# A change to a kernel

A Trainium2 kernel in raw Bass. Each change is traced through the code before it is run; then its result is given, and at the end why.

## The inputs

From the reference program:

~~~python
D_MODEL = 1024
BATCH = 1
SEQ = 1024
DEPTH = 1
CHUNK = 64
QBLOCK = 128
EPS = 1e-6
GLA_HEADS = 4
GLA_DK = 64
GLA_DV = 128
GLA_GATE_RANK = 16
GLA_GATE_NORMALIZER = 16.0
GLA_LOG_GATE_MIN = -1.0
MLA_HEADS = 8
MLA_Q_RANK = 256
MLA_KV_RANK = 128
MLA_NOPE = 64
MLA_ROPE = 32
MLA_V = 64
ROPE_BASE = 10000.0
GLA_QK_W = GLA_HEADS * GLA_DK
GLA_V_W = GLA_HEADS * GLA_DV
D_PROJ = 2 * GLA_QK_W + 2 * GLA_V_W + GLA_GATE_RANK + MLA_Q_RANK + MLA_KV_RANK + MLA_ROPE
D_MIX = GLA_V_W + MLA_HEADS * MLA_V
D_FF = 4 * D_MODEL
kernel_name = 'hymba_gla_mla_sqrelu_chunk_causal'
_drawn_inputs = setup_inputs
def setup_inputs(seed: int = 0) -> dict:
    key = jax.random.key(seed)
    ks = jax.random.split(key, 20)
    f32 = jnp.float32
    def w(k, shape, fan_in):
        return jax.random.normal(k, shape, f32) * fan_in ** -0.5
    def gain(k, shape):
        return 1.0 + 0.05 * jax.random.normal(k, shape, f32)
    x = jax.random.normal(ks[0], (BATCH, SEQ, D_MODEL), f32)
    offset = jax.random.randint(ks[1], (BATCH, 1), 0, 64, dtype=jnp.int32) * CHUNK
    positions = (offset + jnp.arange(SEQ, dtype=jnp.int32)[None, :]).astype(jnp.int32)
    return {
        'x': x,
        'positions': positions,
        'attn_norm': gain(ks[2], (DEPTH, D_MODEL)),
        'w_in': w(ks[3], (DEPTH, D_MODEL, D_PROJ), D_MODEL),
        'w_gate_up': w(ks[4], (DEPTH, GLA_GATE_RANK, GLA_QK_W), GLA_GATE_RANK),
        'b_gate': 0.1 * jax.random.normal(ks[5], (DEPTH, GLA_QK_W), f32),
        'gla_out_norm': gain(ks[6], (DEPTH, GLA_DV)),
        'q_a_norm': gain(ks[7], (DEPTH, MLA_Q_RANK)),
        'w_uq': w(ks[8], (DEPTH, MLA_Q_RANK, MLA_HEADS * (MLA_NOPE + MLA_ROPE)), MLA_Q_RANK),
        'kv_a_norm': gain(ks[9], (DEPTH, MLA_KV_RANK)),
        'w_ukv': w(ks[10], (DEPTH, MLA_KV_RANK, MLA_HEADS * (MLA_NOPE + MLA_V)), MLA_KV_RANK),
        'q_head_norm': gain(ks[11], (DEPTH, MLA_NOPE + MLA_ROPE)),
        'k_head_norm': gain(ks[12], (DEPTH, MLA_NOPE + MLA_ROPE)),
        'w_out': w(ks[13], (DEPTH, D_MIX, D_MODEL), D_MIX),
        'mlp_norm': gain(ks[14], (DEPTH, D_MODEL)),
        'w_up': w(ks[15], (DEPTH, D_MODEL, D_FF), D_MODEL),
        'w_down': w(ks[16], (DEPTH, D_FF, D_MODEL), D_FF),
    }
def setup_inputs(seed=0):
    import zlib
    import numpy as np
    out = dict(_drawn_inputs(seed))
    spreads = {}
    factors = {'b_gate': 15.71,
     'q_a_norm': 8.0,
     'kv_a_norm': 7.91,
     'q_head_norm': 8.0,
     'k_head_norm': 8.0,
     'w_gate_up': 7.217,
     'gla_out_norm': 8.0,
     'mlp_norm': 4.596}
    for name, (base, spread) in spreads.items():
        noise = np.random.default_rng([zlib.crc32(name.encode()), seed]).standard_normal(out[name].shape)
        drawn = base * np.exp(spread * noise) if base else spread * noise
        out[name] = jnp.asarray(drawn.astype(out[name].dtype))
    for name, factor in factors.items():
        out[name] = (out[name] * factor).astype(out[name].dtype)
    return out
~~~

## The kernel

This version passes the check below. Parts that the changes do not touch are left out, as marked.

~~~python
from contextlib import ExitStack
import concourse.bass as bass
from concourse import mybir
F32 = mybir.dt.float32
F32R = mybir.dt.float32r
I32 = mybir.dt.int32
ALU = mybir.AluOpType
ACT = mybir.ActivationFunctionType
AX = mybir.AxisListType
P = 128
T, D, FF = 1024, 1024, 4096
NB = T // P
KT = D // P
W = 512
NH = D // W
EPS = 1e-6
CHUNK = 64
GH, GDK, GDV, GR = 4, 64, 128, 16
GT = GH * GDK // P
GATE_NORM, LOG_GATE_MIN = 16.0, -1.0
MH, QR, KVR, NOPE, ROPE, MV = 8, 256, 128, 64, 32, 64
DQK = NOPE + ROPE
# ... lines 23 to 29 left out
RING = 4
SLICES = 10
FT = W // P
IN_GROUPS, OUT_GROUPS = 4, NH
UG = FF // W
UP_RING = 3
UW = W // 2
KP = KT // 2
# ... lines 38 to 47 left out
D_STEPS = PAIRS * len(PASSES)
# ... lines 49 to 51 left out
TWO_PI = 6.283185307179586
TWO_PI_A = 6.28125
# ... lines 54 to 59 stand in the diff
    x_d = x[0].rearrange("(b p) d -> b p d", p=P)
    out_d = out[0].rearrange("(b p) d -> b p d", p=P)
# ... lines 62 to 66 left out
    with ctx:
        ctx.enter_context(nc.allow_non_contiguous_dma(reason="gains and positions of a few KB, laid by partition"))
        def sem(name):
            return ctx.enter_context(nc.semaphore(name))
        base = -(-nc.sbuf_base // 64) * 64
        KB = 1024
        def at(name, shape, offset, dt=F32):
            return nc.alloc_sbuf_tensor_at(name, shape, dt, offset=base + offset)
        A, B, X, E, RAW, GB, C = 0, 64 * KB, 128 * KB, 160 * KB, 192 * KB, 200 * KB, 204 * KB
        a_hi = at("a_hi", [P, 2, KT, W], A, F32R)
        a_lo = at("a_lo", [P, 2, KT, W], A + 32 * KB, F32R)
        raw = at("raw", [P, RING, W], RAW)
        x0 = at("x0", [P, NB, D], X)
        gain = at("gain", [P, D], GB)
        wi_hi = at("wi_hi", [P, SLICES, W], B, F32R)
# ... lines 82 to 89 stand in the diff
        freq = at("freq", [P, HALF], 118 * KB)
        m_qk = at("m_qk", [P, 2, 2 * MH, DQK], 128 * KB)
        m_sq = at("m_sq", [P, 2 * MH, DQK], 140 * KB)
        m_rc = at("m_rc", [P, 2 * MH, 2, HALF], 158 * KB)
# ... lines 94 to 100 stand in the diff
        z_stage = at("z_stage", [P, 2, W], 170 * KB)
        zm = at("zm", [P, NB, ZM], 174 * KB)
        tanh_g = at("tanh_g", [P, W], 188 * KB)
        junk = at("junk", [P, QR], 118 * KB + 512)
        gqk = at("gqk", [P, 2, DQK], GB)
        gn = at("gn", [P, GDV], GB + 768)
        wgate = at("wgate", [GR, GH * GDK], GB + 1280)
# ... lines 108 to 130 left out
        up_raw = [at(f"up_raw{n}", [P, KT, UW], offset) for n, offset in enumerate((120 * KB, RAW, 64 * KB, 72 * KB))]
# ... lines 132 to 167 left out
        bg = small("bg", [P, GT])
        ga = small("ga", [P, 3])
# ... lines 170 to 182 left out
        ps = ctx.enter_context(nc.psum_tensor("ps", [P, 8, W], F32))
        def bank4(n, parts=P):
            return ps[0:parts, n, :].rearrange("p (h c) -> p h c", c=P)
        def a_block(tile, k, b):
            return tile[:, b // 4, k, b % 4 * P:(b % 4 + 1) * P]
        x_in = [sem(f"x_in{b}") for b in range(NB)]
        raw_in = [sem(f"raw_in{s}") for s in range(RING)]
# ... lines 190 to 196 stand in the diff
        gqk_ready = sem("gqk_ready")
        rope_arg, rope_ready = sem("rope_arg"), sem("rope_ready")
        slice_free = sem("slice_free")
        qkT_ready, qkT_out, gateT_ready, gateT_out = sem("qkT_ready"), sem("qkT_out"), sem("gateT_ready"), sem("gateT_out")
        logit_ready, logit_out, softplus_ready = sem("logit_ready"), sem("logit_out"), sem("softplus_ready")
# ... lines 202 to 206 left out
        ogT_ready, g_mix_hi, g_mix_lo, cum_ready = sem("ogT_ready"), sem("g_mix_hi"), sem("g_mix_lo"), sem("cum_ready")
        qf_ready = sem("qf_ready")
        c_ss_ready, c_rs_ready, c_ready = sem("c_ss_ready"), sem("c_rs_ready"), sem("c_ready")
        cT_ready, cT_out, qkv_ready, qkv_out = sem("cT_ready"), sem("cT_out"), sem("qkv_ready"), sem("qkv_out")
# ... lines 211 to 216 left out
        pn_ready = sem("pn_ready")
        pT_ready, pT_out, pT_out2, pv_done = sem("pT_ready"), sem("pT_out"), sem("pT_out2"), sem("pv_done")
# ... lines 219 to 232 stand in the diff
        block = ctx.enter_context(nc.Block())
        IDENT, FREQ, ONES = 1, 2, 3
        def raw_value(q, k):
# ... lines 236 to 241 stand in the diff
        UP_ORDER = ([(g, product) for g in range(2) for product in (P1, P2)]
                    + [(g, product) for g in range(UG) for product in range(7) if g >= 2 or product >= P5])
# ... lines 244 to 253 left out
            return (6 if g == 1 and product in (P1, P2) else BANK_OF[product]) + i
        ALL_T = 4 * NB // 2
# ... lines 256 to 262 stand in the diff
                    P7: two[:, 0:KP, :], P3: one[:, KP:KT, :], P4: two[:, KP:KT, :]}[product]
        def up_factor(product):
# ... lines 265 to 267 left out
            half, ks = {P1: (0, slice(0, KP)), P2: (0, slice(KP, KT)), P5: (1, slice(0, KP)), P3: (1, slice(KP, KT))}[product]
            return a_hi[:, half, ks, :], a_lo[:, half, ks, :]
        def t_place(n, b):
            cols = slice((b - NB // 2) * P, (b - NB // 2 + 1) * P)
# ... lines 272 to 279 left out
        def raw_right(t):
            return {P5: 2, P1: 1, P7: 2, P6: 1, P2: 1, P3: 2, P4: 0}[pass_of(t)]
        LEFT_STEPS = [t for t in range(D_STEPS) if raw_left(t)]
        RIGHT_STEPS = [t for t in range(D_STEPS) if raw_right(t)]
        def left_landed(t):
            n = LEFT_STEPS.index(t)
# ... lines 286 to 292 stand in the diff
        def right_raw(t, n):
            return r_raw[:, RIGHT_STEPS.index(t) % 4, n, :]
        def right_source(t):
            f = t % PAIRS
            return t_all[f // 4][:, f % 4, :] if pass_of(t) in (P5, P6, P4) else right_raw(t, 0)
# ... lines 298 to 305 left out
        def row_tile(q, k):
            return OUT_ORDER[k] if IN_GROUPS <= q < Q_UP else k
        START = [6, 8, 11, 13, 16, 18, 20, 22]
        LATENT_SUMS, LATENTS, LATENTS_T, HEADS, HEAD_SUMS, HEAD_NORMS = -1, 0, 1, 2, 3, 4
        HEADS_T_AT = [at_step + (6 if b < NB // 2 else 5) for b, at_step in enumerate(START)]
        def prep(s, stage):
# ... lines 312 to 318 stand in the diff
        BEHIND = 3
# ... lines 320 to 341 left out
        @block.sync
# ... lines 343 to 349 stand in the diff
                    piece(0, k, w_in_d[k, :, C_MLA:C_MLA + MLA_W])
                    sp.dma_start(raw[:, k % RING, MLA_W:ZM],
                                 w_in_d[k, :, C_GATE:C_GATE + GR]).then_inc(raw_in[k % RING], 16)
# ... lines 353 to 358 left out
            def queries(u):
                if u >= 2:
                    sp.wait_ge(s_ready, UNIT * (u - 1))
                p, half = divmod(u, 2)
# ... lines 363 to 375 left out
            def stores(s):
# ... lines 377 to 386 left out
                if b is not None:
                    blk = slice(b * P, (b + 1) * P)
                    sp.wait_ge(qT_out, b + 1)
                    sp.dma_start(q_d[:, :, blk].rearrange("h d t -> d h t"), q_stage[:, :, :]).then_inc(q_stored, 16)
                    sp.wait_ge(kT_out, b + 1)
                    sp.dma_start(k_d[:, :, blk].rearrange("h d t -> d h t"), k_stage[:, :, :]).then_inc(k_stored, 16)
                if s == HEADS_T_AT[-1]:
# ... lines 394 to 398 left out
                    for n in range(2):
                        half = slice(n * NB // 2, (n + 1) * NB // 2)
                        sp.dma_start(m_v[:, half, :], v_d[half].rearrange("b p n -> p b n")).then_inc(v_in[n], 16)
                    queries(1)
            for q in range(IN_GROUPS):
# ... lines 404 to 406 left out
                if q == 0:
                    sp.wait_ge(alo_done, 2 * NB)
                    sp.dma_start(m_uq[:, :, :], w_uq[0].rearrange("(k p) n -> p k n", p=P)).then_inc(mla_w_in, 16)
                    sp.dma_start(m_ukv[:, :], w_ukv[0]).then_inc(mla_w_in, 16)
# ... lines 411 to 438 left out
            def up_load(g, half):
                tile, landed, _ = up_buffer(g, half)
                sp.dma_start(tile[:, :, :], w_up_d[2 * g + half]).then_inc(landed, 16)
            sp.wait_ge(z_ready, NB * (IN_GROUPS + 1))
# ... lines 443 to 469 left out
            def w_tile(f, k, n):
                return w_down_d[2 * f + k, :, n * W:(n + 1) * W]
            def down_load(t):
                product, f = pass_of(t), t % PAIRS
                if product == P5:
                    if f >= 4:
                        sp.wait_ge(dlhi_done, t - 3)
                    if f in (4, 8, 12):
                        sp.wait_ge(part_ready, 2 * (turn_of(UG - 1, (P6, P7, P4)[f // 4 - 1]) + 1))
                    if f % 2 == 0 and f >= 10:
                        all_stored(f // 2 + 1)
                    sp.dma_start(s_all[f // 4][:, f % 4, :], h_d[HS1, f]).then_inc(s1_in[f % 4], 16)
                if raw_left(t):
# ... lines 483 to 487 left out
                    if product == P1 and f == 0:
                        for k in range(2):
                            sp.wait_ge(keep_stored[k], 16 * UG // 2)
                    sp.dma_start(l_raw[:, n % 4, :], h_d[kind, f]).then_inc(l_in[n % 4], 16)
                if raw_right(t):
                    n = RIGHT_STEPS.index(t)
                    if n >= 4:
                        sp.wait_ge(drlo_done, RIGHT_STEPS[n - 4] + 1)
# ... lines 496 to 502 stand in the diff
                    hidden_stores(max(g, 1), (0, 1))
                if g + 2 < UG:
# ... lines 505 to 510 left out
            sp.wait_ge(ulo_done, turn_of(UG - 2, P4) + 1)
# ... lines 512 to 514 left out
            sp.wait_ge(ulo_done, turn_of(UG - 1, P3) + 1)
# ... lines 516 to 530 left out
            def result_out(half, n, last_pass):
                for k in range(4):
                    b, cols = 4 * half + k, slice(n * W, (n + 1) * W)
                    sp.wait_ge(y_out, 4 * PASS[last_pass] + k + 1)
                    sp.dma_start(out_d[b, :, cols], xs[:, XPOS[b], cols]).then_inc(stored, 16)
# ... lines 536 to 545 left out
        def _(pool):
            steps = [0]
            def step(ins):
                steps[0] += 1
                ins.then_inc(pool_step, 1)
                pool.wait_ge(pool_step, steps[0])
# ... lines 552 to 554 left out
            def low_part(q, k):
                pool.wait_ge(whi_done, KT * q + k + 1)
                pool.tensor_tensor(w_lo[q % 2][:, row_tile(q, k), :], raw[:, k % RING, :], w_hi[q % 2][:, row_tile(q, k), :].bitcast(F32),
                                   ALU.subtract).then_inc(wlo_done, 1)
            def in_low_part(q, k):
                width = ZM if q == 0 else W
                n = KT * q + k
                pool.wait_ge(whi_done, n + 1)
                pool.tensor_tensor(wi_lo[:, n % SLICES, 0:width], raw[:, k % RING, 0:width],
                                   wi_hi[:, n % SLICES, 0:width].bitcast(F32), ALU.subtract).then_inc(wlo_done, 1)
# ... lines 565 to 575 left out
            pool.dma_start(bg[:, :], b_gate[0].rearrange("(t p) -> p t", p=P)).then_inc(consts_in, 16)
            x_rstd(2)
            pool.dma_start(ga[:, 0:2], q_a_norm[0].rearrange("(t p) -> p t", p=P)).then_inc(consts_in, 16)
            pool.dma_start(ga[:, 2:3], kv_a_norm[0].rearrange("(t p) -> p t", p=P)).then_inc(consts_in, 16)
# ... lines 580 to 587 left out
            pool.memset(ones[:, :], 1.0).then_inc(const_ready, 1)
# ... lines 589 to 593 left out
            def behind(s):
                if s == NB - 1:
                    pool.wait_ge(phase_in, 64)
                    pool.tensor_scalar(gqk[:, 0, :], gqk[:, 0, :], SCALE, None, ALU.mult).then_inc(gqk_ready, 1)
# ... lines 598 to 602 left out
                if b is not None:
# ... lines 604 to 608 left out
                    pool.tensor_copy(m_qk[:, b % 2, MH:2 * MH, NOPE:DQK],
                                     zm[:, b, QR + KVR:MLA_W].unsqueeze(1).broadcast_to([P, MH, ROPE])).then_inc(kpe_ready, 1)
                b = prep(s, HEAD_SUMS)
                if b is not None:
                    pool.wait_ge(h_ss_ready, b + 1)
                    rsqrt(h_rs[:, :], h_ss[:, :], 1.0, h_rs_ready)
            pool.wait_ge(wlo_done, KT)
            for q in range(IN_GROUPS):
# ... lines 617 to 623 stand in the diff
            pool.memset(state[:, :, :, :], 0.0).then_inc(sc_zero, 1)
            def decays(c):
                pool.wait_ge(qkT_out, c + 1)
                pool.wait_ge(g_exp, 4 * c + 3)
                pool.tensor_tensor(g_ke[:, c % 2, :, :], g_ke[:, c % 2, :, :], g_k[:, c % 2, :, :],
                                   ALU.mult).then_inc(ke_ready, 1)
                pool.wait_ge(g_exp, 4 * c + 4)
                pool.tensor_tensor(g_qf[:, c % 2, :, :], g_qf[:, c % 2, :, :], g_q[:, c % 2, :, :],
                                   ALU.mult).then_inc(qf_ready, 1)
# ... lines 633 to 635 left out
            def normalize(i):
# ... lines 637 to 639 left out
                pool.tensor_scalar(rows, rows, m_rden[:, i % NB:i % NB + 1], 1.0, ALU.mult, ALU.mult).then_inc(pn_ready, 1)
# ... lines 641 to 656 left out
            def t_low(pos, which):
                b = XORD[pos]
                for n in which:
# ... lines 660 to 662 left out
                    pool.tensor_tensor(lo, t_new[n][:, :, :], hi.bitcast(F32), ALU.subtract).then_inc(tlo_done, 1)
            def up_low(g, product):
                n = turn_of(g, product)
                pool.wait_ge(uhi_done, n + 1)
                pool.tensor_tensor(ua_lo[n % UP_RING][:, :, :], up_source(g, product), ua_hi[n % UP_RING][:, :, :].bitcast(F32),
                                   ALU.subtract).then_inc(ulo_done, 1)
# ... lines 669 to 683 left out
            for t in range(D_STEPS):
                pool.wait_ge(dlhi_done, t + 1)
                pool.tensor_tensor(slot(dl_lo, t), left_source(t), slot(dl_hi, t).bitcast(F32),
                                   ALU.subtract).then_inc(dllo_done, 1)
        @block.scalar
        def _(act):
            steps = [0]
            def step(ins):
                steps[0] += 1
                ins.then_inc(act_step, 1)
                act.wait_ge(act_step, steps[0])
            def copy(dst, src, scale=1.0):
                return act.activation(dst, src, ACT.Copy, scale=scale)
            def in_high_part(q, k):
                width = ZM if q == 0 else W
                n = KT * q + k
                act.wait_ge(raw_in[k % RING], raw_value(q, k))
# ... lines 701 to 706 left out
                copy(wi_hi[:, n % SLICES, 0:width], raw[:, k % RING, 0:width]).then_inc(whi_done, 1)
            def high_part(q, k):
                act.wait_ge(raw_in[k % RING], raw_value(q, k))
                copy(w_hi[q % 2][:, row_tile(q, k), :], raw[:, k % RING, :]).then_inc(whi_done, 1)
# ... lines 711 to 718 left out
            def norm_hi(r, b):
                for j in range(2):
                    n = 2 * (NB * r + b) + j
                    act.wait_ge(xT_ready, n + 1)
                    copy(a_block(a_hi, slice(4 * j, 4 * j + 4), b), bank4(4 + j)).then_inc(ahi_done, 1)
# ... lines 724 to 728 left out
            def behind(s):
                b = heads_T(s)
                if b is not None:
# ... lines 732 to 735 left out
                    copy(q_stage[:, 4:8, :], bank4(5, DQK)).then_inc(qT_out, 1)
# ... lines 737 to 744 left out
                b = prep(s, LATENTS_T)
                if b is not None:
                    if b == 0:
                        act.wait_ge(alo_done, 2 * NB)
# ... lines 749 to 755 stand in the diff
                    for i in range(2):
                        copy(zgateT[:, i * W:(i + 1) * W], ps[0:GR, 5 + i, :]).then_inc(gateT_out, 1)
                b = prep(s, HEADS)
                if b is not None:
# ... lines 760 to 775 left out
                    act.activation(m_sq[:, :, :], qk, ACT.Square, scale=float(DQK) ** -0.5).then_inc(sq_ready, 1)
                if s == NB:
                    act.wait_ge(rope_arg, 1)
                    act.activation(sin[:, :, :], sin[:, :, :], ACT.Sin).then_inc(rope_ready, 1)
# ... lines 780 to 786 stand in the diff
            x_load(1)
            x_square(0)
# ... lines 789 to 796 left out
            for b in range(NB):
# ... lines 798 to 804 left out
                    for k in range(2):
                        in_high_part(1, k)
# ... lines 807 to 812 stand in the diff
                    if q == 2:
                        act.wait_ge(z_ready, NB * q + b + 1)
                        if b >= 1:
                            act.wait_ge(z_out, NB * q + b)
                        act.activation(tanh_g[:, :], ps[:, (NB * q + b) % 3, :], ACT.Tanh, scale=0.5).then_inc(tanh_ready, 1)
                    if q + 1 < IN_GROUPS and b in (0, NB - 1):
# ... lines 819 to 821 left out
            def gla_exps(c):
# ... lines 823 to 826 left out
                copy(g_k[:, c % 2, :, :], bank4(7)[:, GT:2 * GT, :]).then_inc(qkT_out, 1)
# ... lines 828 to 836 left out
            def gla_mix_hi(c):
                act.wait_ge(ogT_ready, c + 1)
                copy(a_block(a_hi, slice(0, GH), c), bank4(7)).then_inc(g_mix_hi, 1)
            def gla(c, n):
                if n == 2 and c >= 1:
                    gla_mix_hi(c - 1)
                if n == 4 and c + 1 < NB:
                    act.wait_ge(keT_ready, c + 1)
                    act.wait_ge(sc_ready, 2 * c + 2)
                    copy(ke_tok[:, c, :], ps[:, 7, 2 * P:4 * P]).then_inc(keT_out, 1)
# ... lines 847 to 861 left out
            def pT_copy(i):
                if by_scalar(i):
# ... lines 864 to 866 left out
                    copy(m_pT[:, i % 3, 0:n, :], bank4(bank)[:, 0:n, :]).then_inc(pT_out, 1)
            def mla_mix_hi(p, half):
                act.wait_ge(pv_done, 8 * p + 4 * half + 4)
                copy(a_hi[:, half, GH + p, :], ps[:, 6, :]).then_inc(m_mix_hi, 1)
# ... lines 871 to 897 left out
            def x_high(pos):
                b = XORD[pos]
                for j in range(2):
                    half = slice(KP * j, KP * j + KP)
# ... lines 902 to 978 left out
            for t in range(D_STEPS):
# ... lines 980 to 998 left out
                copy(slot(dr_hi, t), right_source(t)).then_inc(drhi_done, 1)
        @block.vector
        def _(dve):
            steps = [0]
            def step(ins):
                steps[0] += 1
                ins.then_inc(dve_step, 1)
                dve.wait_ge(dve_step, steps[0])
            def stt(out_, in0, scalar, in1, op0, op1):
                return dve.scalar_tensor_tensor(out=out_, in0=in0, scalar=scalar, in1=in1, op0=op0, op1=op1)
            def norm_x(r, b, src, dst):
                dve.wait_ge(rstd_ready, NB * r + b + 1)
                stt(dst, src[:, b, :], rstd[:, r, b:b + 1], gain[:, :], ALU.mult, ALU.mult).then_inc(xn_ready, 1)
            def norm_lo(r, b):
                for j in range(2):
# ... lines 1014 to 1016 left out
                    dve.tensor_tensor(a_block(a_lo, four, b), bank4(4 + j),
                                      a_block(a_hi, four, b).bitcast(F32), ALU.subtract).then_inc(alo_done, 1)
# ... lines 1019 to 1038 left out
            def tile_out(s):
# ... lines 1040 to 1049 left out
                elif q == 2:
                    dve.wait_ge(phase_in, 64)
                    dve.wait_ge(tanh_ready, b + 1)
                    step(stt(z_stage[:, n % 2, :], tanh_g[:, :], 1.0, tile, ALU.add, ALU.mult))
# ... lines 1054 to 1060 stand in the diff
                dve.wait_ge(h_rs_ready, b + 1)
                step(dve.tensor_tensor(qk, qk, h_rs[:, :].unsqueeze(2).broadcast_to([P, 2 * MH, DQK]), ALU.mult))
                dve.wait_ge(gqk_ready, 1)
                for i in range(2):
                    part = qk[:, i * MH:(i + 1) * MH, :]
                    last = dve.tensor_tensor(part, part, gqk[:, i, :].unsqueeze(1).broadcast_to([P, MH, DQK]), ALU.mult)
# ... lines 1067 to 1070 left out
                s = sin[:, b, :].unsqueeze(1).unsqueeze(1).broadcast_to([P, 2 * MH, 2, HALF])
                dve.tensor_tensor(m_rc[:, :, :, :], pair, c, ALU.mult)
                step(dve.tensor_tensor(m_rs[:, :, :, :], pair, s, ALU.mult))
                dve.tensor_tensor(pair[:, :, 0, :], m_rc[:, :, 0, :], m_rs[:, :, 1, :], ALU.subtract)
                dve.tensor_tensor(pair[:, :, 1, :], m_rs[:, :, 0, :], m_rc[:, :, 1, :], ALU.add).then_inc(qk_ready, 1)
            def gate_sums(t):
# ... lines 1077 to 1087 stand in the diff
                if b is not None:
                    dve.wait_ge(headT_ready, 2 * b + 2)
                    if b >= 1:
                        dve.wait_ge(k_stored, 16 * b)
                    dve.tensor_copy(k_stage[:, 0:4, :], bank4(6, DQK))
                    dve.tensor_copy(k_stage[:, 4:8, :], bank4(7, DQK)).then_inc(kT_out, 1)
                b = prep(s, LATENTS)
                if b is not None:
                    dve.wait_ge(c_rs_ready, b + 1)
                    dve.tensor_scalar(zm[:, b, 0:QR], zm[:, b, 0:QR], c_rs[:, b, 0:1], None, ALU.mult)
                    dve.tensor_scalar(zm[:, b, QR:QR + KVR], zm[:, b, QR:QR + KVR], c_rs[:, b, 1:2], None,
                                      ALU.mult).then_inc(c_ready, 1)
                if s == LOGITS:
# ... lines 1101 to 1110 stand in the diff
                    if b >= 1:
                        dve.wait_ge(h_rs_ready, b)
                    dve.tensor_reduce(h_ss[:, :], m_sq[:, :, :], AX.X, ALU.add).then_inc(h_ss_ready, 1)
                b = prep(s, HEAD_NORMS)
                if b is not None:
                    head_norms(b)
            def first_low_part(k):
# ... lines 1118 to 1123 stand in the diff
                first_low_part(k)
            norm_lo(0, 0)
            norm_x(0, 1, x0, x0[:, 1, :])
            for k in range(RING, KT):
                first_low_part(k)
            for b in range(NB):
                if b + 2 < NB:
# ... lines 1131 to 1143 stand in the diff
                cum = g_cum[:, :, c * P:(c + 1) * P]
                if c >= 2:
                    dve.wait_ge(o_ready, c - 1)
                dve.tensor_tensor(g_qs[:, c % 2, :, :], cum, cum[:, :, CHUNK - 1:CHUNK].broadcast_to([P, GT, P]),
                                  ALU.subtract).then_inc(from_mid, 1)
                dve.tensor_tensor(g_ke[:, c % 2, :, :], cum[:, :, P - 1:P].broadcast_to([P, GT, P]), cum,
                                  ALU.subtract).then_inc(to_last, 1)
            def gla_decayed(c):
                dve.wait_ge(qkT_out, c + 1)
                dve.wait_ge(g_exp, 4 * c + 2)
                dve.tensor_tensor(g_qs[:, c % 2, :, :], g_qs[:, c % 2, :, :], g_q[:, c % 2, :, :], ALU.mult).then_inc(qs_ready, 1)
                dve.tensor_tensor(g_ks[:, c % 2, :, :], g_ks[:, c % 2, :, :], g_k[:, c % 2, :, :], ALU.mult).then_inc(qs_ready, 1)
            def gla_mask(c, odd):
# ... lines 1157 to 1161 left out
                dve.copy_predicated(sc[:, odd::2, :], causal[:, :].unsqueeze(1).broadcast_to([P, GT, P]),
                                    bank4(7)[:, 0:GT, :]).then_inc(sc_ready, 1)
# ... lines 1164 to 1177 left out
            def gla_sums(c):
# ... lines 1179 to 1181 left out
                dve.tensor_reduce(g_ss[:, :], osq[:, :, :], AX.X, ALU.add).then_inc(g_ss_ready, 1)
# ... lines 1183 to 1190 left out
            def gla_lo(c):
                heads = slice(0, GH)
                dve.wait_ge(g_mix_hi, c + 1)
                dve.tensor_tensor(a_block(a_lo, heads, c), bank4(7), a_block(a_hi, heads, c).bitcast(F32),
                                  ALU.subtract).then_inc(g_mix_lo, 1)
# ... lines 1196 to 1419 left out
            def down_low(t):
                dve.wait_ge(drhi_done, t + 1)
                tt(slot(dr_lo, t), right_source(t), slot(dr_hi, t).bitcast(F32), ALU.subtract).then_inc(drlo_done, 1)
# ... lines 1423 to 1450 left out
        def _(pe):
            def mm(dst, lhsT, rhs, start, stop, onto=False):
                return pe.matmul(dst, lhsT, rhs, start=start, stop=stop, skip_group_check=onto)
            def split_product(dst, hi, lo, rhs_hi, rhs_lo, first, last, onto=False):
                mm(dst, hi, rhs_hi, first, False, onto)
                mm(dst, hi, rhs_lo, False, False, onto)
                return mm(dst, lo, rhs_hi, False, last, onto)
# ... lines 1458 to 1466 left out
            def in_project(q, b, between=None):
# ... lines 1468 to 1471 left out
                for k in range(KT):
# ... lines 1473 to 1479 stand in the diff
                    if b == NB - 1 and k < KT - 1:
                        last.then_inc(slice_free, 1)
                last.then_inc(z_ready, 1)
            def project(q, pos, between=None):
                n = NB * q + pos
                b = pos if q == IN_GROUPS else XORD[pos]
# ... lines 1486 to 1488 left out
                for k in range(KT):
                    if between is not None and k == KT - 2:
                        between()
                    tile = row_tile(q, k)
                    if q == IN_GROUPS and tile == 0:
                        pe.wait_ge(g_mix_lo, b + 1)
# ... lines 1495 to 1501 stand in the diff
            def behind(s):
                b = heads_T(s)
                if b is not None:
                    pe.wait_ge(qk_ready, b + 1)
                    pe.wait_ge(qkv_out, min(b + 2, NB))
                    if b == 0:
                        pe.wait_ge(logit_out, 4)
# ... lines 1509 to 1511 left out
                    for i in range(2 * MH):
                        last = pe.transpose(bank4(4 + i // 4, DQK)[:, i % 4, :], m_qk[:, b % 2, i, :], ident[:, :])
                        if i % MH == MH - 1:
                            last.then_inc(headT_ready, 1)
                b = prep(s, LATENTS_T)
# ... lines 1517 to 1543 stand in the diff
                    pe.wait_ge(qkv_out, 1)
                    for b in range(NB):
                        last = pe.transpose(bank4(5 + b // 4, GR)[:, b % 4, :], zm[:, b, MLA_W:ZM], ident[:, :])
                    last.then_inc(gateT_ready, 1)
                if s == LOGITS:
# ... lines 1549 to 1618 left out
            def scores(i):
                h, b = STEPS[i]
                nk = (b + 1) * P
                before = before_in_banks(i)
# ... lines 1623 to 1629 stand in the diff
                    u = i // UNIT
                    pe.wait_ge(q_in[u % 2], 16 * (u // 2 + 1))
                    pe.wait_ge(k_in[u // 2 % 2], 32 * (u // 4 + 1))
                for c in range(0, nk, W):
                    n = min(W, nk - c)
                    last = mm(scores_at(i)[:, c:c + n], m_qT[i // UNIT % 2][:, h % 2, b % 4 * P:(b % 4 + 1) * P],
# ... lines 1636 to 1740 left out
            def up_product(g, product):
                n = turn_of(g, product)
                xh, xl = up_factor(product)
                for i in range(2):
                    up_ready(g, product, i)
                    cols = slice(i * P, (i + 1) * P)
# ... lines 1747 to 1795 left out
~~~

## The check

Each version is built for the chip and then run in the instruction-level simulator with its race detector on. The run must end, and the outputs must be finite and agree with the reference within bounds. A version can fail by a data race, a semaphore race, a deadlock, NaN or inf, wrong values, a read of memory that it has not written, or a refusal by the build. The simulator fills memory that was never written with NaN and refuses most reads of bytes that still belong to an earlier tile.

## Change 1, to the kernel above

~~~diff
--- before.py
+++ after.py
@@ -54,6 +54,7 @@
 TWO_PI_B = 0.0019350051879882812
 TWO_PI_C = TWO_PI - TWO_PI_A - TWO_PI_B
 ROUND = 12582912.0
+LEAST_LOGIT = 2.0 * GATE_NORM * LOG_GATE_MIN
 PI_SAFE = 3.1415925
 def layer(nc, x, positions, attn_norm, w_in, w_gate_up, b_gate, gla_out_norm, q_a_norm, w_uq,
           kv_a_norm, w_ukv, q_head_norm, k_head_norm, w_out, mlp_norm, w_up, w_down, out):
@@ -82,8 +83,7 @@
         wi_lo = at("wi_lo", [P, SLICES, W], B + 20 * KB, F32R)
         zqk = at("zqk", [P, NB, W], 104 * KB)
         g_cum = at("g_cum", [P, GT, T], 120 * KB)
-        g_log = at("g_log", [P, GT, T], 104 * KB)
-        zgateT = at("zgateT", [GR, T], 112 * KB)
+        zgateT = at("zgateT", [GR, T], 124 * KB)
         ones = at("ones", [P, P], 116 * KB)
         rk = at("rk", [P, NB, HALF], 117 * KB)
         rt = at("rt", [P, NB, HALF], 117 * KB + 512)
@@ -94,7 +94,12 @@
         m_rs = at("m_rs", [P, 2 * MH, 2, HALF], 190 * KB)
         m_uq = at("m_uq", [P, QR // P, MH * DQK], 146 * KB)
         m_ukv = at("m_ukv", [P, MH * (NOPE + MV)], 152 * KB)
-        m_cT = at("m_cT", [P, 3, P], 156 * KB)
+        m_uq_lo = at("m_uq_lo", [P, QR // P, MH * DQK], 146 * KB, F32R)
+        m_ukv_lo = at("m_ukv_lo", [P, MH * (NOPE + MV)], 152 * KB, F32R)
+        m_uq_hi = at("m_uq_hi", [P, QR // P, MH * DQK], 106 * KB, F32R)
+        m_ukv_hi = at("m_ukv_hi", [P, MH * (NOPE + MV)], 112 * KB, F32R)
+        c_hi = at("c_hi", [P, 3, P], 156 * KB, F32R)
+        c_lo = [at(f"c_lo{n}", [P, P], offset * KB // 2, F32R) for n, offset in enumerate((233, 239, 315))]
         q_stage = at("q_stage", [DQK, MH, P], 160 * KB)
         k_stage = at("k_stage", [DQK, MH, P], 164 * KB)
         v_stage = at("v_stage", [P, MH * MV], 168 * KB)
@@ -190,7 +195,8 @@
         gain_in, consts_in, phase_in, mla_w_in = sem("gain_in"), sem("consts_in"), sem("phase_in"), sem("mla_w_in")
         stored = sem("stored")
         const_ready, pool_step, dve_step, act_step = sem("const_ready"), sem("pool_step"), sem("dve_step"), sem("act_step")
-        whi_done, wlo_done = sem("whi_done"), sem("wlo_done")
+        whi_done, wlo_done, wlo_done2 = sem("whi_done"), sem("wlo_done"), sem("wlo_done2")
+        mla_hi, mla_lo, clo_done = sem("mla_hi"), sem("mla_lo"), sem("clo_done")
         ssq_ready, rstd_ready, xn_ready = sem("ssq_ready"), sem("rstd_ready"), sem("xn_ready")
         xT_ready, ahi_done, alo_done = sem("xT_ready"), sem("ahi_done"), sem("alo_done")
         z_ready, z_out = sem("z_ready"), sem("z_out")
@@ -219,14 +225,14 @@
         m_mix_hi, m_mix_lo = sem("m_mix_hi"), sem("m_mix_lo")
         xt_free, t_ready, thi_done, tlo_done = sem("xt_free"), sem("t_ready"), sem("thi_done"), sem("tlo_done")
         x2_stored = [sem(f"x2_stored{n}") for n in range(NB // 2)]
-        up_in = [sem(f"up_in{n}") for n in range(4)]
+        w_landed = [sem(f"w_landed{n}") for n in range(4)]
         sums_ready, uhi_done, ulo_done, part_ready = sem("sums_ready"), sem("uhi_done"), sem("ulo_done"), sem("part_ready")
         p1_out, p5_out, u2_ready, u3_ready = sem("p1_out"), sem("p5_out"), sem("u2_ready"), sem("u3_ready")
         c11_ready, stage_ready = sem("c11_ready"), sem("stage_ready")
         x12_out, x_own_out = sem("x12_out"), sem("x_own_out")
         stage_stored = [sem(f"stage_stored{n}") for n in range(STAGES)]
         keep_stored, pairs_ready = [sem(f"keep_stored{n}") for n in range(2)], sem("pairs_ready")
-        s1_in, l_in, r_in = ([sem(f"{name}{n}") for n in range(4)] for name in ("s1_in", "l_in", "r_in"))
+        s1_in, l_in = ([sem(f"{name}{n}") for n in range(4)] for name in ("s1_in", "l_in"))
         d_sum, dlhi_done, drhi_done, dllo_done, drlo_done = (sem(name) for name in
                                                               ("d_sum", "dlhi_done", "drhi_done", "dllo_done", "drlo_done"))
         tile_done, y_out = sem("tile_done"), sem("y_out")
@@ -236,6 +242,11 @@
             n = 2 * q + k // RING + 1
             return 16 * n + (16 * (k // RING + 1) if isinstance(q, int) and q == 0 else 32)
         Q_UP = IN_GROUPS + OUT_GROUPS
+        def low_by_vector(n):
+            return KT <= n < KT * IN_GROUPS and n % KT in (3, 5, 7)
+        def low_made(n):
+            of_vector = sum(low_by_vector(m) for m in range(n + 1))
+            return (wlo_done2, of_vector) if low_by_vector(n) else (wlo_done, n + 1 - of_vector)
         OUT_ORDER = [GH + i for i in range(MH // 2 - 1)] + list(range(GH)) + [KT - 1]
         N_SUMS = 4
         UP_PRODUCTS = 7 * UG
@@ -256,7 +267,7 @@
         def up_buffer(g, half):
             n = 2 * g + half
             buffer = (0, 2, 3, 1)[n % 4]
-            return up_raw[buffer], up_in[buffer], 16 * (n // 4 + 1)
+            return up_raw[buffer], w_landed[buffer], 16 * (n // 4 + 1)
         def up_source(g, product):
             one, two = up_buffer(g, 0)[0], up_buffer(g, 1)[0]
             return {P1: one[:, 0:KP, :], P2: one[:, KP:KT, :], P5: s_one[:, :, :], P6: one[:, 0:KP, :],
@@ -286,7 +297,7 @@
             return l_in[n % 4], 16 * (n // 4 + 1)
         def right_landed(t):
             n = RIGHT_STEPS.index(t)
-            return r_in[n % 4], 16 * sum(raw_right(u) for u in RIGHT_STEPS[n % 4:n + 1:4])
+            return w_landed[n % 4], 16 * (2 * UG // 4 + sum(raw_right(u) for u in RIGHT_STEPS[n % 4:n + 1:4]))
         def left_source(t):
             f = t % PAIRS
             return l_raw[:, LEFT_STEPS.index(t) % 4, :] if raw_left(t) else s_all[f // 4][:, f % 4, :]
@@ -312,7 +323,7 @@
             return START.index(s - stage) if s - stage in START else None
         def heads_T(s):
             return HEADS_T_AT.index(s) if s in HEADS_T_AT else None
-        GATE_T, LOGITS = NB + 1, NB + 3
+        GATE_T, LOGITS, GATE_SUMS = NB + 1, NB + 3, 3 * NB + 3
         ORDER = (0, 3, 1, 2), (4, 7, 5, 6)
         STEPS = [(2 * p + s, b) for p in range(MH // 2) for half in range(2) for b in ORDER[half] for s in range(2)]
         UNIT = NB
@@ -343,7 +354,7 @@
         def _(sp):
             def piece(q, k, src):
                 if not (isinstance(q, int) and q == 0 and k < RING):
-                    sp.wait_ge(wlo_done, KT * q + k - RING + 1)
+                    sp.wait_ge(*low_made(KT * q + k - RING))
                 sp.dma_start(raw[:, k % RING, 0:src.shape[-1]], src).then_inc(raw_in[k % RING], 16)
             def in_piece(q, k):
                 if q == 0:
@@ -496,7 +507,7 @@
                     tiles = {P5: ((0, 1), (0, 0)), P1: ((0, 0),), P7: ((1, 1), (0, 1)), P6: ((1, 1),), P2: ((1, 0),),
                              P3: ((1, 1), (1, 0))}[product]
                     for m, (k, half) in enumerate(tiles):
-                        sp.dma_start(right_raw(t, m), w_tile(f, k, half)).then_inc(r_in[n % 4], 16)
+                        sp.dma_start(right_raw(t, m), w_tile(f, k, half)).then_inc(w_landed[n % 4], 16)
             hidden_stores(0, (0, 1))
             for g in range(UG - 1):
                 if g != 1:
@@ -617,7 +628,8 @@
                 for b in range(NB):
                     if q + 1 < IN_GROUPS and b in (0, NB - 1):
                         for k in range(0, 2) if b == 0 else range(2, KT):
-                            in_low_part(q + 1, k)
+                            if not low_by_vector(KT * (q + 1) + k):
+                                in_low_part(q + 1, k)
                     behind(NB * q + b)
             pool.wait_ge(kT_out, NB)
             pool.memset(sc[:, :, :], 0.0).then_inc(sc_zero, 1)
@@ -749,7 +761,7 @@
                         act.wait_ge(consts_in, 64)
                     act.wait_ge(cT_ready, b + 1)
                     for i in range(3):
-                        last = copy(m_cT[:, i, :], ps[:, 3, i * P:(i + 1) * P], ga[:, i:i + 1])
+                        last = copy(c_hi[:, i, :], ps[:, 3, i * P:(i + 1) * P], ga[:, i:i + 1])
                     last.then_inc(cT_out, 1)
                 if s == GATE_T:
                     act.wait_ge(gateT_ready, 1)
@@ -780,7 +792,6 @@
                     act.activation(cos[:, :, :], cos[:, :, :], ACT.Sin).then_inc(rope_ready, 1)
                 if s == LOGITS + 1:
                     act.wait_ge(logit_out, 2 * GT)
-                    step(act.activation(g_cum[:, :, :], g_log[:, :, :], ACT.Abs))
                     step(act.activation(g_cum[:, :, :], g_cum[:, :, :], ACT.Exp, scale=-1.0))
                 if s == LOGITS + 2:
                     act.activation(g_cum[:, :, :], g_cum[:, :, :], ACT.Ln, bias=1.0).then_inc(softplus_ready, 1)
@@ -807,6 +818,9 @@
                 if b == NB - 1:
                     for k in range(2, KT):
                         in_high_part(1, k)
+                    act.wait_ge(mla_w_in, 32)
+                    copy(m_uq_hi[:, :, :], m_uq[:, :, :]).then_inc(mla_hi, 1)
+                    copy(m_ukv_hi[:, :], m_ukv[:, :]).then_inc(mla_hi, 1)
                 behind(b)
             for q in range(1, IN_GROUPS):
                 for b in range(NB):
@@ -1054,7 +1068,8 @@
                     g4 = z_stage[:, n % 2, :].rearrange("p (h v) -> p h v", h=GH)
                     stt(g4, g4, 0.5, gn[:, :].unsqueeze(1).broadcast_to([P, GH, GDV]), ALU.mult, ALU.mult).then_inc(z_out, 1)
                 else:
-                    dve.wait_ge(cum_ready, GT)
+                    if b == 6:
+                        dve.wait_ge(cum_ready, GT)
                     dve.tensor_copy(zqk[:, b, :], tile).then_inc(z_out, 1)
             def head_norms(b):
                 qk = m_qk[:, b % 2, :, :]
@@ -1077,11 +1092,10 @@
                 dve.wait_ge(softplus_ready, 1)
                 if t == 0:
                     dve.wait_ge(const_ready, ONES)
-                step(stt(g_log[:, t, :], g_log[:, t, :], 0.0, g_cum[:, t, :], ALU.min, ALU.subtract))
-                step(dve.tensor_scalar(g_log[:, t, :], g_log[:, t, :], 1.0 / GATE_NORM, LOG_GATE_MIN, ALU.mult, ALU.max))
+                step(dve.tensor_scalar(g_cum[:, t, :], g_cum[:, t, :], -1.0 / GATE_NORM, LOG_GATE_MIN, ALU.mult, ALU.max))
                 for b in range(NB):
                     blk = slice(b * P, (b + 1) * P)
-                    last = dve.tensor_tensor_scan(g_cum[:, t, blk], ones[:, :], g_log[:, t, blk], 0.0, ALU.mult, ALU.add)
+                    last = dve.tensor_tensor_scan(g_cum[:, t, blk], ones[:, :], g_cum[:, t, blk], 0.0, ALU.mult, ALU.add)
                 last.then_inc(cum_ready, 1)
             def behind(s):
                 b = heads_T(s)
@@ -1101,10 +1115,17 @@
                     for n in range(2 * GT):
                         t, i = n // 2, n % 2
                         dve.wait_ge(logit_ready, n + 1)
-                        dve.tensor_scalar(g_log[:, t, i * W:(i + 1) * W], ps[:, 4 + n, :], bg[:, t:t + 1], None,
-                                          ALU.add).then_inc(logit_out, 1)
-                if s - 3 - LOGITS in range(GT):
-                    gate_sums(s - 3 - LOGITS)
+                        dve.tensor_scalar(g_cum[:, t, i * W:(i + 1) * W], ps[:, 4 + n, :], bg[:, t:t + 1], LEAST_LOGIT,
+                                          ALU.add, ALU.max).then_inc(logit_out, 1)
+                if s - GATE_SUMS in range(GT):
+                    gate_sums(s - GATE_SUMS)
+                b = prep(s, LATENTS_T)
+                if b is not None:
+                    dve.wait_ge(cT_out, b + 1)
+                    for i in range(3):
+                        last = stt(c_lo[i][:, :], ps[:, 3, i * P:(i + 1) * P], ga[:, i:i + 1], c_hi[:, i, :].bitcast(F32),
+                                   ALU.mult, ALU.subtract)
+                    last.then_inc(clo_done, 1)
                 b = prep(s, HEAD_SUMS)
                 if b is not None:
                     dve.wait_ge(sq_ready, b + 1)
@@ -1118,6 +1139,13 @@
                 dve.wait_ge(whi_done, k + 1)
                 dve.tensor_tensor(wi_lo[:, k, 0:ZM], raw[:, k % RING, 0:ZM], wi_hi[:, k, 0:ZM].bitcast(F32),
                                   ALU.subtract).then_inc(wlo_done, 1)
+            def in_low_parts(q):
+                for k in range(KT):
+                    n = KT * q + k
+                    if low_by_vector(n):
+                        dve.wait_ge(whi_done, n + 1)
+                        dve.tensor_tensor(wi_lo[:, n % SLICES, :], raw[:, k % RING, :], wi_hi[:, n % SLICES, :].bitcast(F32),
+                                          ALU.subtract).then_inc(wlo_done2, 1)
             dve.wait_ge(gain_in, 16)
             norm_x(0, 0, x0, x0[:, 0, :])
             for k in range(RING):
@@ -1131,13 +1159,22 @@
                     norm_x(0, b + 2, x0, x0[:, b + 2, :])
                 if b + 1 < NB:
                     norm_lo(0, b + 1)
+                if b == NB - 1:
+                    in_low_parts(1)
                 tile_out(b)
+                if b == NB - 1:
+                    dve.wait_ge(mla_hi, 1)
+                    dve.tensor_tensor(m_uq_lo[:, :, :], m_uq[:, :, :], m_uq_hi[:, :, :].bitcast(F32), ALU.subtract)
+                    dve.wait_ge(mla_hi, 2)
+                    dve.tensor_tensor(m_ukv_lo[:, :], m_ukv[:, :], m_ukv_hi[:, :].bitcast(F32), ALU.subtract).then_inc(mla_lo, 1)
                 behind(b)
                 if b == NB - 2:
                     rotary_turns()
                 if b == NB - 1:
                     rotary_angles()
             for s in range(NB, NB * IN_GROUPS - 1):
+                if s % NB == NB - 1:
+                    in_low_parts(s // NB + 1)
                 tile_out(s)
                 behind(s)
             def gla_decays(c):
@@ -1473,7 +1510,7 @@
                     if between is not None and k == KT // 2:
                         between()
                     if b == 0:
-                        pe.wait_ge(wlo_done, KT * q + k + 1)
+                        pe.wait_ge(*low_made(KT * q + k))
                     w = (KT * q + k) % SLICES
                     last = split_product(ps[:, n % 3, 0:width], a_block(a_hi, k, b), a_block(a_lo, k, b),
                                          wi_hi[:, w, 0:width], wi_lo[:, w, 0:width], k == 0, k == KT - 1)
@@ -1495,7 +1532,7 @@
                     if q == IN_GROUPS and tile == KT - 1:
                         pe.wait_ge(m_mix_lo, MH - 1 if b < NB // 2 else MH)
                     if b == 0:
-                        pe.wait_ge(wlo_done, KT * q + k + 1)
+                        pe.wait_ge(*low_made(KT * q + k))
                     last = split_product(ps[:, n % 4, :], a_block(a_hi, tile, b), a_block(a_lo, tile, b),
                                          w_hi[q % 2][:, tile, :], w_lo[q % 2][:, tile, :], k == 0, k == KT - 1)
                 last.then_inc(z_ready, 1)
@@ -1517,27 +1554,30 @@
                 if b is not None:
                     pe.wait_ge(c_ready, b + 1)
                     if b >= 1:
-                        pe.wait_ge(cT_out, b)
+                        pe.wait_ge(clo_done, b)
                     for i in range(3):
                         last = pe.transpose(ps[:, 3, i * P:(i + 1) * P], zm[:, b, i * P:(i + 1) * P], ident[:, :])
                     last.then_inc(cT_ready, 1)
                 b = prep(s, HEADS)
                 if b is not None:
                     if b == 0:
-                        pe.wait_ge(mla_w_in, 32)
+                        pe.wait_ge(mla_lo, 1)
                         pe.wait_ge(alo_done, 2 * NB)
                         pe.wait_ge(ssq_ready, NB)
                     elif b == 1:
                         pe.wait_ge(gateT_out, 2)
                     else:
                         pe.wait_ge(kT_out, b - 1)
-                    pe.wait_ge(cT_out, b + 1)
+                    pe.wait_ge(clo_done, b + 1)
                     for j in range(2):
+                        cols = slice(4 * j * DQK, 4 * (j + 1) * DQK)
                         for i in range(QR // P):
-                            mm(ps[:, 4 + j, 0:4 * DQK], m_cT[:, i, :], m_uq[:, i, 4 * j * DQK:4 * (j + 1) * DQK],
-                               i == 0, i == QR // P - 1)
+                            split_product(ps[:, 4 + j, 0:4 * DQK], c_hi[:, i, :], c_lo[i][:, :], m_uq_hi[:, i, cols],
+                                          m_uq_lo[:, i, cols], i == 0, i == QR // P - 1)
                     for j in range(2):
-                        last = mm(ps[:, 6 + j, :], m_cT[:, 2, :], m_ukv[:, j * W:(j + 1) * W], True, True)
+                        cols = slice(j * W, (j + 1) * W)
+                        last = split_product(ps[:, 6 + j, :], c_hi[:, 2, :], c_lo[2][:, :], m_ukv_hi[:, cols],
+                                             m_ukv_lo[:, cols], True, True)
                     last.then_inc(qkv_ready, 1)
                 if s == GATE_T:
                     pe.wait_ge(z_out, NB)
@@ -1623,7 +1663,7 @@
                 if before is not None:
                     pe.wait_ge(p_ready, before + 1)
                 elif i == 0:
-                    pe.wait_ge(cT_out, NB)
+                    pe.wait_ge(clo_done, NB)
                 else:
                     pe.wait_ge(z_out, NB * IN_GROUPS - 3 + i)
                 if i % UNIT == 0:
~~~

### Trace

1. Hunks in order.
- `LEAST_LOGIT` = 2·16·(−1) = −32.
- `g_log` removed; `zgateT` moves from 112 KB to 124 KB.
- `m_cT` replaced: `m_uq_lo` at 146, `m_ukv_lo` at 152 (on top of `m_uq`, `m_ukv`), `m_uq_hi` at 106, `m_ukv_hi` at 112, `c_hi` at 156, `c_lo` at 116.5, 119.5, 157.5 KB.
- New semaphores `wlo_done2`, `mla_hi`, `mla_lo`, `clo_done`; `up_in` becomes `w_landed`; `r_in` removed.
- `low_by_vector`, `low_made` added; `up_buffer` and `right_landed` use `w_landed`.
- `GATE_SUMS` = 27.
- SP: `piece` waits through `low_made`; right loads increment `w_landed`.
- Pool skips the vector's slices.
- ACT: writes `c_hi`; Abs removed; high parts of the MLA weights.
- DVE: `cum_ready` wait only at b == 6; `gate_sums` in place on `g_cum`; logits into `g_cum`; `c_lo`; `in_low_parts`; MLA low parts.
- PE: `low_made` waits, `clo_done` for `cT_out`, `mla_lo` for `mla_w_in`, split products.

2. Layout. `m_uq_hi` is 2·768·4 = 6 KB, 106 to 112; `m_ukv_hi` 4 KB, 112 to 116, ending at `ones`. `c_lo[0]` 116.5 to 117 lies between `ones` (512 B) and `rk`. `junk` is 118.5 to 119.5, then `c_lo[1]` to 120. `c_hi` is 1.5 KB, 156 to 157.5, `c_lo[2]` to 158 where `m_rc` starts. All fit. `zgateT` (124 to 128, partitions 0 to 15) equals `g_cum[:, 1, :]`. `zqk[:, b]` is 104+2b to 106+2b: blocks 1 to 3 cover `m_uq_hi`, 4 and 5 `m_ukv_hi`, 6 `ones` and `c_lo[0]`, 7 `c_lo[1]`.

3. Does a `zqk` write (q = 3, tile n = 24+b) race PE reads of the high weights? HEADS stage is START+2: 8, 10, 13, 15, 18, 20, 22, 24; the last read is PE `behind(24)`. Block 1 is tile 25. If PE runs `behind(24)` between tiles 24 and 25, `z_ready` for tile 25 fires after those matmuls, since the Trainium skill, "TensorE: Matmul & The Clock Gate", states that matmuls complete in program order. The tight start at 106 KB rather than 104 fits this. The PE loop and the head of `tile_out` are left out, so the order is not confirmed from printed lines. Block 0 (104 to 106) now has no old tenant, so dropping its `cum_ready` wait costs nothing.

4. `cum_ready` at b == 6. `gate_sums` runs in DVE `behind(27)` and `behind(28)`; tile 30 is b = 6. The DVE loop covers s up to 30; order is `tile_out(s)`, `behind(s)`, so both increments precede the wait for 2. The wait protects `ones` against the overwrite. `softplus_ready` comes at ACT s = 13. No cycle.

5. `zgateT` against the logits. ACT writes it at s = 9; PE reads it at s = 11 for four matmuls; DVE writes `g_cum[:, t, i*W:]` after `logit_ready ≥ n+1`. n = 0, 1 write 120 to 124. n = 2 writes 124 to 126, which is `zgateT[:, 0:512]`, read by matmuls with i = 0 (n = 0 and 2 under the DVE's indexing t = n//2, i = n%2), both done at count 3. n = 3 writes the second half after count 4. The PE lines are left out; with that indexing the overlap closes.

6. Gate values. log sigmoid(x) = −ln(1+exp(−x)). With x ≥ −32, exp(32) ≈ 7.9e13 is finite, the Ln is about 32, scaled −2, clamped to −1, the same as unclamped. Large positive x gives exp → 0 as before. ACT waits `logit_out ≥ 4`, Exp is stepped before Ln, DVE waits `softplus_ready`. The in-place scan has identical input and output ranges, after a stepped `tensor_scalar`. The Ln accuracy at large arguments matters only until 16, where the clamp takes over.

7. `low_made` counts. Vector slices: n = 11, 13, 15, 19, 21, 23, 27, 29, 31. n = 7: (`wlo_done`, 8). n = 8 → 9, 10 → 11, 11 → (`wlo_done2`, 1), 12 → 13−1 = 12, 14 → 15−2 = 13, 16 → 17−3 = 14, 31 → (`wlo_done2`, 9), 32 → 33−9 = 24. `wlo_done` gets 8 from DVE, then 5 per group from Pool: 23 after n = 30, so 24 at n = 32 matches. `pool.wait_ge(wlo_done, KT)` still orders Pool's increments behind DVE's first eight. Any left-out wait on `wlo_done` with old counts cannot be seen.

8. Ring and slices. SP's load n waits for the low of n−4, whichever engine made it; the high of n−4 precedes that low. The DVE write of `wi_lo[n % 10]` waits `whi_done ≥ n+1`, the same guard as Pool's; ACT's `slice_free` wait sits in left-out lines and passes through `whi_done`.

9. Deadlock at s = 7? DVE: `norm_lo(0,7)` came at b = 6, so PE can run tile 7. `in_low_parts(1)` precedes `tile_out(7)`. n = 11 needs ACT high 11, slot 1 freed inside tile 7. Tile 7 uses bank 7 % 3 = 1, freed by `tile_out(4)`. n = 15 uses slot 5, freed within tile 7; its load waits low 11 (DVE, done). n = 13's load waits low 9, n = 14's low 10, both Pool; Pool's 12 and 14 need only ACT. At s = 15, q = 1: ACT's earlier `behind(14)` needs HEADS_T b = 1 (s = 14), fed by DVE `behind` steps ≤ 14, all ahead of `in_low_parts(2)`. At s = 23 the Tanh for b = 7 precedes ACT's high parts and waits `z_ready ≥ 24` and `z_out ≥ 23`: `tile_out(22)` is already issued. Then highs 26 to 31 follow, DVE makes its lows, then `tile_out(23)`. No cycle found.

10. MLA split. SP loads the weights after `alo_done ≥ 16`, reached at DVE b = 6. ACT waits `mla_w_in ≥ 32`, both DMAs. DVE waits `mla_hi` 1 and 2, overwriting each raw tile in place only after ACT read it. `mla_lo` rides on the second instruction only; the vector queue is in order and the two touch different bytes. PE waits `mla_lo ≥ 1` at s = 8. Earlier tenants of 106 to 116: `wi_lo` ends at 104; none printed.

11. `c_hi`/`c_lo`. LATENTS_T at s = 7, 9, 12…; DVE waits `cT_out ≥ b+1`, so ACT and DVE read bank 3 in turn; the Trainium skill, "PSUM — Partial Sum Buffer", warns that two readers of one bank collide, and this wait excludes that. One PSUM input, a pointer scalar in SBUF: legal. `ga` is ordered through ACT's `consts_in` wait. The next transpose waits `clo_done ≥ b`. Overwriting `c_hi`, `c_lo` for b+1 follows `cT_ready ≥ b+2`, whose transposes come after HEADS b (s = START+2 against next START+1 ≥ START+3). At START gap 2: HEADS 0 at 8, LATENTS_T 1 at 9. Ordered. At s = 7, DVE waits `mla_hi` before `behind(7)`; ACT's copies precede its `behind(7)`; PE's transposes need `c_ready` from s = 6. No cycle.

12. `w_landed`. Up loads: 16 over 4 buffers, each reaching 64; `2*UG//4` = 4 gives the base 64. `n % 4` against the buffer permutation is harmless as all end at 64, provided up loads have landed and been waited on before the first right load. The wait on `ulo_done` for group UG−2 is printed ahead; the call sites of `down_load` are left out.

13. Weighing. No printed line yields a certain fault. The riskiest accesses are the `zqk` block 1 write over `m_uq_hi`, closed by `z_ready` of tile 25 behind PE's s = 24 matmuls, and the shared `w_landed`, closed by the base of 64. A race from the tight aliasing or a build refusal of float32r aliases remains possible. The forecast is a pass.

Verdict before the run: it passes the check (chance of passing: 62 in 100).

### Result

The version passed the check.

## Why change 1 passed

A near version failed with a data race:

~~~text
PsumBankConflict: PSUM bank conflict (core 0): DVE READ(ps) and the earlier Activation READ(ps) both use PSUM bank 3, partitions 0-31, and nothing orders them: the earlier instruction is Activation instruction #56 and engine DVE is only synchronized with Activation instructions through #54.
Prior Instruction I-2119 : ACT Activation out=[dt.float32r@c_hi_73_set+256:[[384, 128], [1, 128]]] in=[dt.float32@ps_set+1792:[[4096, 128], [1, 128]], 0, dt.float32@ga_170_set+2:[[3, 128], [1, 1]], 0] func=ActivationFunctionType.Copy  update:S[cT_out]++1
[cut]
~~~

From that version to this one:

~~~diff
--- before.py
+++ after.py
@@ -762,5 +762,6 @@
                     act.wait_ge(cT_ready, b + 1)
                     for i in range(3):
-                        copy(c_hi[:, i, :], ps[:, 3, i * P:(i + 1) * P], ga[:, i:i + 1]).then_inc(cT_out, 1)
+                        last = copy(c_hi[:, i, :], ps[:, 3, i * P:(i + 1) * P], ga[:, i:i + 1])
+                    last.then_inc(cT_out, 1)
                 if s == GATE_T:
                     act.wait_ge(gateT_ready, 1)
@@ -1068,4 +1069,6 @@
                     stt(g4, g4, 0.5, gn[:, :].unsqueeze(1).broadcast_to([P, GH, GDV]), ALU.mult, ALU.mult).then_inc(z_out, 1)
                 else:
+                    if b == 6:
+                        dve.wait_ge(cum_ready, GT)
                     dve.tensor_copy(zqk[:, b, :], tile).then_inc(z_out, 1)
             def head_norms(b):
@@ -1119,6 +1122,6 @@
                 b = prep(s, LATENTS_T)
                 if b is not None:
+                    dve.wait_ge(cT_out, b + 1)
                     for i in range(3):
-                        dve.wait_ge(cT_out, 3 * b + i + 1)
                         last = stt(c_lo[i][:, :], ps[:, 3, i * P:(i + 1) * P], ga[:, i:i + 1], c_hi[:, i, :].bitcast(F32),
                                    ALU.mult, ALU.subtract)
~~~

The riskiest new access is the second reader of PSUM bank 3. The change has ScalarE copy three column blocks of `ps[:, 3, ...]` into `c_hi`, and VectorE read the same blocks to form `c_lo`. The deciding rule comes from the Trainium skill, "PSUM — Partial Sum Buffer": two engines in one bank and 32-partition quadrant collide, two readers of disjoint columns included, so the guard goes by bank, not by address. The message agrees with it.

The passing code increments once, `last.then_inc(cT_out, 1)`, on the third copy, and VectorE runs `dve.wait_ge(cT_out, b + 1)` before its first read. All three ScalarE reads therefore precede it.

The near version incremented on every copy and waited `3 * b + i + 1` per block. For b = 0, i = 0 the count is 1, so VectorE reads block 0 while two copies are unordered. The message fits: VectorE is synchronized through #54, and the prior I-2119 is #56. Its output offset +256 in `c_hi` is i = 2, and its input offset 1792 = 3·512 + 256 lies in bank 3. The VectorE instruction is cut from the message and is likely the first `stt` into `c_lo[0]`. The diff's other hunk, the `cum_ready` wait at b == 6, sits before a `zqk` write and does not order the two reads of bank 3 that the message names. No chip run is shown, so the pass settles nothing there.

The trace in hindsight. Step 11 decided it: it named two readers of bank 3 and closed them with `cT_out ≥ b+1`, the wait the near version weakened. Step 13 omitted this access from its riskiest list.

Step 2 states nothing false, but it leaves out tenants of two `zqk` blocks: "4 and 5 `m_ukv_hi`" after "blocks 1 to 3" is right, but "6 `ones` and `c_lo[0]`" omits `rk` and `rt` at 117 to 118, and "7 `c_lo[1]`" omits `freq` and `junk` at 118 to 119.5; both lists are incomplete.

Steps 3, 5, 7, 8, 9, 10 and 12 rested in part on left-out lines. In the simulator, the pass settles the `zqk` and `zgateT` aliasing, the `w_landed` base of 64 and the float32r aliases.

To carry over. When a change adds a second engine that reads a PSUM bank another engine already reads, check that its wait covers the first engine's last access to that bank and quadrant. A wait per column block orders the data but not the bank.
